# A change to a kernel

A Trainium2 kernel in raw Bass. Each change is traced through the code before it is run; then its result is given, and at the end why.

## The inputs

From the reference program:

~~~python
D_MODEL = 1024
BATCH = 1
SEQ = 256
DEPTH = 2
D_FF = 2816
N_NORMS = 6
EPS = 1e-6
HEAD_DIM = 64
CONV_CH = 512
CONV_K = 31
SWA_HQ = 8
SWA_HKV = 2
SWA_G = SWA_HQ // SWA_HKV
WINDOW = 128
BLK = 128
FOX_H = 16
AB_IN = 2 * CONV_CH + SWA_HQ * HEAD_DIM + 2 * SWA_HKV * HEAD_DIM
AB_OUT = CONV_CH + SWA_HQ * HEAD_DIM
FOX_IN = 3 * FOX_H * HEAD_DIM + FOX_H
FOX_OUT = FOX_H * HEAD_DIM
NEG = -1e30
CHUNK = 64
N_A_LAYERS = DEPTH // 2
N_B_LAYERS = DEPTH - N_A_LAYERS
A_HEADS = 8
A_DQK = D_MODEL // 16
A_DV = D_MODEL // 8
A_QK = A_HEADS * A_DQK
A_V = A_HEADS * A_DV
A_IN = 2 * A_QK + 2 * A_V + 2 * A_HEADS
B_HEADS = 16
B_DH = D_MODEL // B_HEADS
B_DIM = B_HEADS * B_DH
LEFT_CHUNKS = 8
BAND = (LEFT_CHUNKS + 1) * CHUNK
MAX_REL = 256
N_REL = 2 * MAX_REL + 1
D_FF_2 = -(-8 * D_MODEL // (3 * 256)) * 256
NEG_INIT = -1e30
_drawn_inputs = setup_inputs
def setup_inputs(seed=0):
    out = dict(first_inputs(seed))
    for name, value in second_inputs(seed + 1).items():
        if name != "x":
            out[name + "_2"] = value
    return out
def setup_inputs(seed=0):
    import zlib
    import numpy as np
    out = dict(_drawn_inputs(seed))
    spreads = {}
    factors = {'a_g_head_2': 4.106, 'b_rel_bias_2': 8.0, 'kv_norm_g_2': 5.711}
    for name, (base, spread) in spreads.items():
        noise = np.random.default_rng([zlib.crc32(name.encode()), seed]).standard_normal(out[name].shape)
        drawn = base * np.exp(spread * noise) if base else spread * noise
        out[name] = __import__('jax').numpy.asarray(drawn.astype(out[name].dtype))
    for name, factor in factors.items():
        out[name] = (out[name] * factor).astype(out[name].dtype)
    return out
~~~

## The kernel

This version passes the check below. Parts that the changes do not touch are left out, as marked.

~~~python
from contextlib import ExitStack
import concourse.bass as bass
from concourse import mybir
F32 = mybir.dt.float32
F32R = mybir.dt.float32r
BF16 = mybir.dt.bfloat16
ALU = mybir.AluOpType
ACT = mybir.ActivationFunctionType
AX_X = mybir.AxisListType.X
P = 128
S = 256
T = S // P
D = 1024
KB = D // P
# ... lines 15 to 21 left out
TAPS = 31
EPS = 1e-6
NEG = -1e30
DH = 64
# ... lines 26 to 29 left out
SWA, FOX, MLSTM, REL = range(4)
HEADS = {SWA: 8, FOX: 16, MLSTM: 8, REL: 16}
HEAD0 = {SWA: 0, FOX: 8, MLSTM: 24, REL: 32}
HEAD0_AUG = {FOX: 0, MLSTM: 16}
# ... lines 34 to 42 stand in the diff
    def add(kind, n_pieces=0, **more):
        nonlocal piece
        steps.append(dict(kind=kind, piece=piece, n=n_pieces, **more))
        piece += n_pieces
    def ffn(index, pre_g, post_g, block):
        add("pre", g=pre_g)
        add("ffn", 2 * NC + NC, index=index, block=block)
        add("post", g=post_g, scale=0.5)
    def mixer(kind, chunks, pre_g, post_g):
        add("pre", g=pre_g)
        for form, what, n in chunks:
            if form == "again":
                add("again", g=what)
            else:
                add("proj", n, mixer=kind, form=form, what=what)
        add("mix", mixer=kind)
        add("out", 4, mixer=kind)
        add("post", g=post_g, scale=1.0)
    ffn(0, ("norm_g", 0, 0), ("norm_g", 0, 1), 1)
    mixer(SWA, [("feature", "a0", 2), ("feature", "a1", 2), ("feature", "q0", 2), ("both", "kv", 1)],
# ... lines 63 to 65 left out
    mixer(FOX, [("token", "v0", 2), ("gates", "z", 0), ("token", "v1", 2), ("sums", "c", 0),
# ... lines 67 to 115 left out
def program(nc, A, out):
# ... lines 117 to 121 left out
    with ExitStack() as ctx:
        def sb(name, shape, dt=F32):
            return ctx.enter_context(nc.sbuf_tensor(name, shape, dt))
        def sem(name):
            return ctx.enter_context(nc.semaphore(name))
# ... lines 127 to 130 left out
        xn = sb("xn", [P, T, D])
        junk = sb("junk", [P, D])
        xt_hi = sb("xt_hi", [P, KB, S], F32R)
        xt_lo = sb("xt_lo", [P, KB, S], F32R)
# ... lines 135 to 141 left out
        epst = sb("epst", [P, 1])
# ... lines 143 to 159 left out
        head_rows = sb("head_rows", [P, 16])
        row_a = sb("row_a", [P, 1])
        row_b = sb("row_b", [P, 1])
# ... lines 163 to 173 left out
        o_gate = mx[:, 0:8, :].rearrange("p a b -> p (a b)").rearrange("p (t n) -> p t n", t=T)
# ... lines 175 to 179 left out
        z = sb("z", [P, T, 16])
        z_neg = sb("z_neg", [P, T, 16])
        z_exp = sb("z_exp", [P, T, 16])
        z_ln = sb("z_ln", [P, T, 16])
# ... lines 184 to 192 stand in the diff
        top = sb("top", [P, 48, T])
        ntop = sb("ntop", [P, 48, T])
        mass = sb("mass", [P, 48, T])
        mass2 = sb("mass2", [P, 48, T])
        em = sb("em", [P, 48, T])
        rmass = sb("rmass", [P, 48, T])
        hs_ms = sb("hs_ms", [P, T, 8])
        hs_r = sb("hs_r", [P, T, 8])
        ps = ctx.enter_context(nc.psum_tensor("ps", [P, 8, 512], F32))
# ... lines 202 to 205 left out
        def half_cols(v, t, half):
            return v[:, t, half * 512:(half + 1) * 512]
# ... lines 208 to 217 left out
        consts_made = sem("consts_made")
        dve_step = sem("dve_step")
        act_step = sem("act_step")
# ... lines 221 to 226 left out
        xt_hi_made = sem("xt_hi_made")
        xt_lo_made = sem("xt_lo_made")
# ... lines 229 to 238 left out
        lf_made = sem("lf_made")
        aug_made = sem("aug_made")
        zw_split = sem("zw_split")
        lf_step = sem("lf_step")
# ... lines 243 to 256 left out
        prob_made = sem("prob_made")
        prob_normed = sem("prob_normed")
        rmass_made = sem("rmass_made")
        prob_turned = sem("prob_turned")
        prob_t_made = sem("prob_t_made")
        o_made = sem("o_made")
# ... lines 263 to 269 stand in the diff
        def rows(w, k0, n, c0, width):
            return w[k0:k0 + n * P, bass.ds(c0, width)].rearrange("(k p) c -> p k c", p=P)
        def ffn_weights(s):
# ... lines 273 to 276 left out
        IN_W = {SWA: A["ab_w_in"][0], FOX: A["fox_w_in"][0], MLSTM: A["a_w_in_2"][0]}
        OUT_W = {SWA: A["ab_w_out"][0], FOX: A["fox_w_out"][0], MLSTM: A["a_w_out_2"][0],
                 REL: A["b_w_o_2"][0]}
        IN_COL = {(SWA, "a"): 0, (SWA, "q"): 2 * CH, (SWA, "kv"): 3 * CH,
                  (FOX, "q"): 0, (FOX, "k"): D, (FOX, "v"): 2 * D, (FOX, "z"): 3 * D,
                  (MLSTM, "q"): 0, (MLSTM, "k"): 512, (MLSTM, "v"): 1024, (MLSTM, "o"): 2048,
                  (MLSTM, "z"): 3072, (REL, "k"): 0, (REL, "v"): D, (REL, "q"): 0}
        def proj_source(s):
# ... lines 285 to 287 left out
            part, at = what[0], int(what[1])
            w = (A["w_kv_2"] if part in "kv" else A["b_w_q_2"][0]) if m == REL else IN_W[m]
            return w, IN_COL[m, part] + (256 if part == "a" else 512) * at
# ... lines 291 to 305 left out
        def chunks_before(s):
            return sum(1 for x in steps[:steps.index(s)] if x["kind"] == "proj")
        def out_half(s, n):
# ... lines 309 to 315 stand in the diff
            def piece(p, pairs, more=0):
                slot = p % RING
                if p >= RING or not isinstance(more, int):
# ... lines 319 to 333 left out
            def columns(w, c0, half):
                def pairs(r):
                    v = r[:, :].rearrange("p (k n) -> p k n", k=4)
                    return [(v[:, 2 * k:2 * k + 2, :], rows(w, half * 512 + 256 * k, 2, c0, 512))
                            for k in range(2)]
                return pairs
            def narrow(w, c0):
                def pairs(r):
                    v = r[:, :].rearrange("p (k n) -> p k n", k=8)
                    return [(v[:, 4 * k:4 * k + 4, :], rows(w, 512 * k, 4, c0, 256)) for k in range(2)]
                return pairs
            for s in steps:
# ... lines 346 to 360 left out
                elif s["kind"] == "proj" and s["n"]:
                    w, c0 = proj_source(s)
# ... lines 363 to 373 left out
                elif s["kind"] == "final":
                    for t in range(T):
                        sp.wait_ge(xn_made, 4 * n_pre + 2 * t + 2)
                        sp.dma_start(out[0, t * P:(t + 1) * P, :], xn[:, t, :]).then_inc(stored, 16)
            sp.wait_ge(stored, 16 * T)
        @block.gpsimd
        def _(pool):
            def spread(v, n=P):
                return v.partition_broadcast(n)
            def gate_columns(m):
                pool.dma_start(zw[:, :, :], rows(IN_W[m], 0, KB, IN_COL[m, "z"], 16)).then_inc(zw_landed, 16)
                bias = A["fox_b_f"][0] if m == FOX else A["a_b_gate_2"][0]
                pool.dma_start(z_bias[:, :], spread(bias)).then_inc(zw_landed, 16)
            n_const = 0
            def const(ins):
                nonlocal n_const
                n_const += 1
                ins.then_inc(consts_made, 1)
            def select(m, pattern, base, mult, fill, op=ALU.not_equal):
                pool.wait_ge(consts_made, n_const)
                const(nc.gpsimd.affine_select(out=m, in_=m, compare_op=op, fill=fill, base=base,
                                              pattern=pattern, channel_multiplier=mult))
            const(nc.gpsimd.memset(ident[:, :], 0.0))
            select(ident[:, :], [[-1, P]], 0, 1, 1.0)
            const(nc.gpsimd.memset(epst[:, :], EPS))
            const(nc.gpsimd.memset(eps4t[:, :], 4 * EPS))
# ... lines 400 to 413 left out
            const(nc.gpsimd.memset(ones[:, :], 1.0))
            const(nc.gpsimd.memset(mean_w[:, :], 1.0 / CH))
            const(nc.gpsimd.memset(upper[:, :], 1.0))
            select(upper[:, :], [[1, P]], 0, -1, 0.0, ALU.is_ge)
            const(nc.gpsimd.memset(flip[:, :], 0.0))
            select(flip[:, :], [[1, P]], 1 - P, 1, 1.0)
            const(nc.gpsimd.memset(ident_b[:, :], 0.0))
            select(ident_b[:, :], [[-1, P]], 0, 1, 1.0)
            const(nc.gpsimd.memset(causal_b[:, :], 0.0))
            select(causal_b[:, :], [[-1, P]], 0, 1, NEG, ALU.is_ge)
# ... lines 424 to 436 stand in the diff
                pool.wait_ge(consts_made, n_const)
                const(nc.gpsimd.tensor_scalar(alibi_b[:, h, :], dist[:, :], -2.0 ** -(h + 1), None, ALU.mult))
            heads_cols = [[0, 8], [-1, S]]
            select(alibi_b[:, :, :], heads_cols, P, 1, NEG, ALU.is_ge)
            select(alibi_b[:, :, :], [[0, 8], [1, S]], -1, -1, NEG, ALU.is_ge)
            const(nc.gpsimd.memset(qz[:, :, :], 0.0))
            const(nc.gpsimd.memset(lf[:, :, :], 0.0))
            const(nc.gpsimd.memset(ig[:, :, :], 0.0))
            const(nc.gpsimd.memset(a_pad[:, :, :], 0.0))
            assert n_const == N_CONST, n_const
            def lo(p):
                slot = p % RING
                pool.wait_ge(hi_made, p + 1)
                nc.gpsimd.tensor_tensor(w_lo[slot][:, :], raw[slot][:, :], w_hi[slot][:, :].bitcast(F32),
                                        ALU.subtract).then_inc(lo_pool, 1)
# ... lines 452 to 457 left out
            gate_columns(FOX)
            for u, s in enumerate(gained):
# ... lines 460 to 464 left out
                if u + 2 < len(gained):
                    ahead = gained[u + 2]
                    if ahead.get("loads") == MLSTM:
                        pool.wait_ge(zw_split, 2)
                        pool.wait_ge(lf_made, 1)
                        gate_columns(MLSTM)
# ... lines 471 to 477 stand in the diff
                    gain_load(u + 2)
                if s["kind"] == "pre" and steps[steps.index(s) + 1].get("mixer") == SWA:
                    for p in pool_pieces:
# ... lines 481 to 483 left out
        def _(act):
            n_step = 0
            def link(ins):
                nonlocal n_step
                n_step += 1
                ins.then_inc(act_step, 1)
            def linked():
                if n_step:
                    act.wait_ge(act_step, n_step)
# ... lines 493 to 499 left out
            def root(src, ln, dst, eps_tile, made):
                linked()
                link(nc.scalar.activation(ln, src, ACT.Ln, bias=eps_tile))
                linked()
                nc.scalar.activation(dst, ln, ACT.Exp, scale=-0.5).then_inc(made, 1)
            def post_square(s, t):
# ... lines 506 to 511 left out
                linked()
                if s["at_normed"]:
                    act.wait_ge(normed_y, 4 * (s["at_normed"] - 1) + 2 * t + 2)
                link(nc.scalar.activation(junk[:, :].rearrange("p (b n) -> p b n", b=2), y_bank(t),
                                          ACT.Square, scale=D ** -0.5 / s["scale"],
                                          accum_out=pssq[:, t:t + 1]))
                eps = epst if s["scale"] == 1.0 else eps4t
                root(pssq[:, t:t + 1], plnv[:, t:t + 1], prstd[:, t:t + 1], eps[:, 0:1], prstd_made)
            def pre_square(s, t):
                if s["post"]:
                    act.wait_ge(x_added, 4 * s["post"]["at"] + 2 * t + 2)
                else:
                    act.wait_ge(x_landed[t], 16)
                linked()
                link(nc.scalar.activation(junk[:, :], x[:, t, :], ACT.Square, scale=D ** -0.5,
# ... lines 527 to 538 stand in the diff
                    nc.scalar.copy(zw_hi[:, :, :], zw[:, :, :]).then_inc(zw_split, 1)
                p, post = s["piece"], s["post"]
                if s["kind"] == "final":
                    for t in range(T):
# ... lines 543 to 545 left out
                elif s["defer"]:
                    if post:
                        post_square(post, 0)
                        hi_upto(p + 1)
                        turn(s, 0)
                        post_square(post, 1)
                        turn(s, 1)
                    else:
                        turn(s, 0, 1)
                        hi_upto(p + 1)
                    pre_square(s, 0)
                    turn(s, 2, 3)
# ... lines 558 to 560 left out
                elif steps[steps.index(s) + 1]["mixer"] == SWA:
# ... lines 562 to 578 left out
            def ffn(s):
                f, p = s["index"], s["piece"]
                def silu(chunk, waits, banks=GU_LOOP):
                    for t in range(T):
# ... lines 583 to 585 left out
                        nc.scalar.activation(sg[:, t, :], ps[:, banks[t], 0:FC], ACT.Silu,
                                             scale=rstd[:, t:t + 1]).then_inc(silu_made, 1)
# ... lines 588 to 611 left out
            def proj(s):
# ... lines 613 to 665 left out
                if form == "gates":
                    act.wait_ge(lf_step, LF_STEPS * (m == MLSTM) + 2)
# ... lines 668 to 673 left out
            def mix(s):
                m = s["mixer"]
                H = HEADS[m]
                for i in range(H + 3):
                    n = HEAD0[m] + i
                    if i < H:
                        bank = i % (2 if m == MLSTM else 4)
                        act.wait_ge(top_made, n + 1)
                        if m == MLSTM:
                            nc.scalar.activation(em[:, n, :], ntop[:, n, :], ACT.Exp)
                        if m == SWA:
                            nc.scalar.activation(em[:, n, :], ntop[:, n, :], ACT.Exp, bias=sinks[:, i:i + 1])
                        for q in range(T):
                            cols = slice(P * q, P * q + P * (q + 1))
                            sums = {} if m == MLSTM else dict(accum_out=mass[:, n, q:q + 1])
                            done = nc.scalar.activation(prob[i % 3][:, cols], ps[:, bank, cols], ACT.Exp,
                                                        bias=ntop[:, n, q:q + 1], **sums)
                        done.then_inc(prob_made, 1)
                    if m == SWA and 0 <= i - 1 < H:
                        act.wait_ge(rmass_made, n)
                        for q in range(T):
                            cols = slice(P * q, P * q + P * (q + 1))
                            pr = prob[(i - 1) % 3][:, cols]
                            done = nc.scalar.activation(pr, pr, ACT.Copy, scale=rmass[:, n - 1, q:q + 1])
                        done.then_inc(prob_normed, 1)
# ... lines 699 to 709 stand in the diff
                            .then_inc(o_hi_made, 1)
                if m == SWA:
                    hi_upto(s["piece"] + RING)
                    twos = [slice(2 * g, 2 * g + 2) for g in range(2)]
                    for g, two in enumerate(twos):
                        act.wait_ge(centered, g + 1)
                        nc.scalar.activation(a_sq[:, two, :], a_in[:, two, :], ACT.Square).then_inc(squared, 1)
                    act.wait_ge(var_made, 1)
                    link(nc.scalar.activation(a_gate[:, 0, :], ps[:, 5, 0:S], ACT.Ln, bias=epst[:, 0:1]))
                    linked()
                    nc.scalar.activation(a_gate[:, 1, :], a_gate[:, 0, :], ACT.Exp, scale=-0.5)\
                        .then_inc(conv_rstd, 1)
                    nc.scalar.preload_act_table_set(SILU_TABLES)
                    for g, two in enumerate(twos):
                        act.wait_ge(conv_normed, g + 1)
                        for b in (2 * g, 2 * g + 1):
                            link(nc.scalar.activation(a_sq[:, b, :], a_in[:, b, :], ACT.Silu,
                                                      bias=conv_cols[:, b, TAPS + 2:TAPS + 3],
                                                      scale=conv_cols[:, b, TAPS + 1:TAPS + 2]))
                        linked()
# ... lines 730 to 750 stand in the diff
            nc.scalar.preload_act_table_set(TABLES)
            act.wait_ge(consts_made, 4)
            hi_upto(0)
            for s in steps:
# ... lines 755 to 757 left out
                elif k == "again":
                    turn(s, 0, 1, 2, 3)
# ... lines 760 to 764 left out
                elif k == "mix":
                    mix(s)
# ... lines 767 to 769 left out
        def _(dve):
            n_step = 0
            def link(ins):
                nonlocal n_step
                n_step += 1
                ins.then_inc(dve_step, 1)
            def linked():
                if n_step:
                    dve.wait_ge(dve_step, n_step)
            def lo(p, more=0):
# ... lines 780 to 783 left out
                nc.vector.tensor_tensor(w_lo[slot][:, :], raw[slot][:, :], w_hi[slot][:, :].bitcast(F32),
                                        ALU.subtract).then_inc(lo_made, 1)
# ... lines 786 to 790 left out
            def post_half(s, t, half):
# ... lines 792 to 801 left out
                nc.vector.scalar_tensor_tensor(out=half_cols(xn, t, half), in0=y, scalar=prstd[:, t:t + 1],
                                               in1=g[:, half * 512:(half + 1) * 512],
                                               op0=ALU.mult, op1=ALU.mult).then_inc(normed_y, 1)
                dve.wait_ge(normed_y, 4 * s["at_normed"] + 2 * t + half + 1)
                nc.vector.tensor_tensor(xh, xh, half_cols(xn, t, half), ALU.add).then_inc(x_added, 1)
            def pre_half(s, t, half):
                g = use_gain(s)[:, half * 512:(half + 1) * 512]
                if s["kind"] != "again":
# ... lines 810 to 813 left out
                if s.get("defer"):
                    ins = nc.vector.tensor_tensor(half_cols(xn, t, half), half_cols(x, t, half), g, ALU.mult)
                else:
                    dve.wait_ge(rstd_made, T * (s["stat"] + 1) - (T - 1 - t if s["kind"] != "again" else 0))
                    ins = nc.vector.scalar_tensor_tensor(
                        out=half_cols(xn, t, half), in0=half_cols(x, t, half), scalar=rstd[:, t:t + 1],
                        in1=g, op0=ALU.mult, op1=ALU.mult)
                ins.then_inc(xn_made, 1)
            def post_tile(s, t):
                for half in range(2):
                    post_half(s, t, half)
            def pre_tile(s, t):
# ... lines 826 to 837 stand in the diff
                    dve.wait_ge(zw_split, 2 * (s["loads"] == MLSTM) + 1)
                    nc.vector.tensor_tensor(zw_lo[:, :, :], zw[:, :, :], zw_hi[:, :, :].bitcast(F32),
                                            ALU.subtract).then_inc(zw_split, 1)
# ... lines 841 to 851 left out
                if s["defer"]:
                    both(0, 0)
                    both(0, 1)
                    turn(s, 0)
                    lo_upto(p)
                    both(1, 0)
                    turn(s, 1)
                    both(1, 1)
                    lo_upto(p + 1)
                    turn(s, 2, 3)
                elif steps[steps.index(s) + 1]["mixer"] == SWA:
# ... lines 863 to 867 left out
                else:
# ... lines 869 to 872 left out
                    again = steps[steps.index(s) + 5]
                    if again["kind"] == "again":
                        dve.wait_ge(turned, 4 * (s["turn"] + 1))
# ... lines 876 to 878 left out
            def ffn(s):
                f, p = s["index"], s["piece"]
                def hidden(at, banks=GU_LOOP):
                    for t in range(T):
                        dve.wait_ge(silu_made, at + t + 1)
                        nc.vector.scalar_tensor_tensor(out=hid[:, t, :], in0=ps[:, banks[t], FC:2 * FC],
                                                       scalar=rstd[:, t:t + 1], in1=sg[:, t, :],
                                                       op0=ALU.mult, op1=ALU.mult).then_inc(hid_made, 1)
                def rest(chunk, parts=(ht_hi, ht_lo), bank=HT_BANK):
                    dve.wait_ge(ht_hi_made, f * NC + chunk + 1)
                    nc.vector.tensor_tensor(parts[1][:, :, :], ps[:, bank, :].rearrange("p (k n) -> p k n", k=2),
                                            parts[0][:, :, :].bitcast(F32), ALU.subtract).then_inc(ht_lo_made, 1)
# ... lines 891 to 922 left out
            def proj(s):
# ... lines 924 to 926 left out
                if what[0] == "a":
                    group = int(what[1])
                    dve.wait_ge(proj_read, s["chunk"] + 1)
                    two = slice(2 * group, 2 * group + 2)
                    nc.vector.tensor_tensor(a_pad[:, two, TAPS - 1:], a_in[:, two, :], a_gate[:, two, :],
                                            ALU.mult).then_inc(a_made, 1)
                    dve.wait_ge(a_made, group + 1)
                    dve.wait_ge(conv_ready, 1)
                    if group == 0:
# ... lines 936 to 940 left out
                if form == "gates":
                    base = LF_STEPS * (m == MLSTM)
# ... lines 943 to 946 left out
                    ins.then_inc(lf_step, 1)
                    dve.wait_ge(lf_step, base + 1)
                    nc.vector.scalar_tensor_tensor(out=z_neg[:, :, :], in0=z[:, :, :], scalar=-1.0, in1=z[:, :, :],
# ... lines 950 to 956 stand in the diff
                        dve.wait_ge(lf_step, base + 4)
                    nc.vector.scalar_tensor_tensor(out=lf[:, :, 16:16 + n_f], in0=z[:, :, f0:16], scalar=0.0,
                                                   in1=z_ln[:, :, f0:16], op0=ALU.min, op1=ALU.subtract)\
# ... lines 960 to 971 stand in the diff
                        head_bias(m, i)
                if what in ("o0", "o1"):
                    dve.wait_ge(proj_read, s["chunk"] + 1)
                    at = 512 * int(what[1])
                    part = o_gate[:, :, at:at + 512]
                    dve.wait_ge(og_landed, 16)
                    for t in range(T):
                        link(nc.vector.tensor_tensor(part[:, t, :], part[:, t, :], og_gain[:, at:at + 512],
                                                     ALU.mult))
            def head_bias(m, i):
                nc.vector.tensor_scalar(aug_h[i % 2][:, :], aug_q[:, :], head_rows[:, i:i + 1], None,
                                        ALU.mult).then_inc(aug_made, 1)
            def mix(s):
                m = s["mixer"]
                H = HEADS[m]
                for i in range(H + 3):
                    n = HEAD0[m] + i
                    if i < H:
                        bank = i % (2 if m == MLSTM else 4)
                        dve.wait_ge(scores_made, n + 1)
                        nc.vector.reduce_max(top[:, n, 0:1], ps[:, bank, 0:P], AX_X)
                        link(nc.vector.reduce_max(top[:, n, 1:2], ps[:, bank, P:3 * P], AX_X))
                        linked()
                        if m == SWA:
                            ins = nc.vector.tensor_scalar(ntop[:, n, :], top[:, n, :], sinks[:, i:i + 1], -1.0,
                                                          ALU.max, ALU.mult)
                        else:
                            ins = nc.vector.tensor_scalar(ntop[:, n, :], top[:, n, :], -1.0, None, ALU.mult)
                        ins.then_inc(top_made, 1)
                        if m in (FOX, MLSTM) and i + 2 < H:
                            head_bias(m, i + 2)
                    if 0 <= i - 1 < H:
# ... lines 1004 to 1020 stand in the diff
                        nc.vector.tensor_tensor(xt_lo[:, kb, :], ps[:, 6 + (j // 2) % 2, 0:S],
                                                xt_hi[:, kb, :].bitcast(F32), ALU.subtract).then_inc(o_lo_made, 1)
# ... lines 1023 to 1040 stand in the diff
                if m == MLSTM:
                    for q in range(T):
                        cols = slice(P * q, P * q + P * (q + 1))
                        ins = nc.vector.scalar_tensor_tensor(out=pr[:, cols], in0=ps[:, 2 + i % 2, cols],
                                                             scalar=1.0, in1=pr[:, cols], op0=ALU.mult,
                                                             op1=ALU.mult, accum_out=mass[:, n, q:q + 1])
                    ins.then_inc(prob_normed, 1)
                    dve.wait_ge(prob_normed, n + 1)
                    link(nc.vector.scalar_tensor_tensor(out=mass2[:, n, :], in0=mass[:, n, :], scalar=-1.0,
                                                        in1=mass[:, n, :], op0=ALU.mult, op1=ALU.max))
                    linked()
                    link(nc.vector.tensor_tensor(top[:, n, :], mass2[:, n, :], em[:, n, :], ALU.max))
                    linked()
                    link(nc.vector.reciprocal(rmass[:, n, :], top[:, n, :]))
                    return
                total = mass
                if m == SWA:
                    link(nc.vector.tensor_tensor(mass2[:, n, :], mass[:, n, :], em[:, n, :], ALU.add))
                    linked()
                    total = mass2
                ins = nc.vector.reciprocal(rmass[:, n, :], total[:, n, :])
                if m == SWA:
                    ins.then_inc(rmass_made, 1)
                    return
                link(ins)
                linked()
# ... lines 1067 to 1070 left out
            def conv_end():
# ... lines 1072 to 1084 left out
                for g, two in enumerate(twos):
                    dve.wait_ge(conv_hi, g + 1)
                    nc.vector.tensor_tensor(xt_lo[:, two, :], a_sq[:, two, :], xt_hi[:, two, :].bitcast(F32),
                                            ALU.subtract).then_inc(conv_lo, 1)
            for s in steps:
                k = s["kind"]
                if k in ("pre", "final"):
                    if k == "pre" and s["stat"] == 1:
                        dve.wait_ge(consts_made, N_CONST)
                    norms(s)
                elif k == "again":
                    turn(s, 0, 1, 2, 3)
# ... lines 1097 to 1101 left out
                elif k == "mix":
                    mix(s)
# ... lines 1104 to 1106 left out
        def _(pe):
# ... lines 1108 to 1113 left out
            def split(p, more=0):
                made, count = lo_count(p)
                pe.wait_ge(made, count + more)
            def x_blocks(kb, t):
# ... lines 1118 to 1133 stand in the diff
                w = [v[p % RING] for v in (w_hi, w_lo)]
                for k in range(4):
                    kb = 4 * half + k
                    cols = slice(512 * k, 512 * (k + 1))
                    ins = three(o, *x_blocks(kb, t), w[0][:, cols], w[1][:, cols], kb == ends[0], kb == ends[1])
                return ins
            def first_product(s, banks, tile0):
                p, pre = s["piece"], steps[steps.index(s) - 1]
                turn_at = 4 * s["after_turn"]
                for g in range(4):
                    t, half = g // 2, g % 2
                    pe.wait_ge(xt_lo_made, turn_at + g + 1)
# ... lines 1146 to 1152 left out
                    if t == 0:
                        turn(pre, 2 + half)
# ... lines 1155 to 1218 left out
            def proj(s):
# ... lines 1220 to 1225 left out
                pe.wait_ge(xt_lo_made, 4 * (s["after_turn"] + 1))
# ... lines 1227 to 1241 left out
                elif form == "sums":
                    pe.wait_ge(lf_made, 1 + (m == MLSTM))
# ... lines 1244 to 1283 left out
            def scores(m, i, n):
                H = HEADS[m]
                bank = i % (2 if m == MLSTM else 4)
# ... lines 1287 to 1291 left out
                elif i >= 4:
                    pe.wait_ge(prob_made, n - 3)
# ... lines 1294 to 1296 left out
                for q in range(T):
# ... lines 1298 to 1307 left out
                    if m == SWA:
                        ins = mm(o, ident_b[:, :], alibi_b[:, i, P * (1 - q):S], start=False, stop=True)
                    elif m == FOX:
                        mm(o, aug_h[i % 2][:, qs], aug_k[:, 0:P * (q + 1)], start=False, stop=False)
                        ins = mm(diagonal, ident_b[:, :], causal_b[:, :], start=False, stop=True)
                    else:
                        mm(diagonal, mx[:, i, 0:P], flip[:, :], start=False, stop=False)
                        if q == 1:
                            mm(ps[:, bank, P:2 * P], mx[:, i, P:S], flip[:, :], start=False, stop=False)
                        ins = mm(diagonal, ident_b[:, :], chunk_b[:, :], start=False, stop=True)
                ins.then_inc(scores_made, 1)
            def mix(s):
                m = s["mixer"]
                H = HEADS[m]
                pe.wait_ge(proj_read, chunks_before(s) - (m != SWA))
                if m == REL:
                    pe.wait_ge(rel_landed, 16)
                for i in range(H + 3):
                    n = HEAD0[m] + i
                    if i < H:
                        scores(m, i, n)
                    j = i - 3
                    if j >= 0:
                        pe.wait_ge(prob_t_made, n - 3 + 1)
# ... lines 1332 to 1338 stand in the diff
                            nc.tensor.matmul(bank[:, P:S], seg(1), v(0), start=True, stop=False)
                            ins = nc.tensor.matmul(bank[:, P:S], seg(2), v(1), start=False, stop=True)
                        else:
                            if j >= 4 and j % 2 == 0:
                                pe.wait_ge(o_lo_made, O_PAIR0[m] + j // 2 - 1)
                            c0 = (j // 4 if m == SWA else j) * DH
                            r = slice(64 * (j % 2), 64 * (j % 2) + 64)
                            v = lambda kt_: vt[:, kt_, c0:c0 + DH]
                            bank = ps[r, 6 + (j // 2) % 2, :]
                            nc.tensor.matmul(bank[:, 0:P], v(0), seg(0), start=True, stop=True)
                            nc.tensor.matmul(bank[:, P:S], v(0), seg(1), start=True, stop=False)
                            ins = nc.tensor.matmul(bank[:, P:S], v(1), seg(2), start=False, stop=True)
                        ins.then_inc(o_made, 1)
                    if 0 <= i - 2 < H:
# ... lines 1353 to 1356 left out
                        if k >= 2:
                            pe.wait_ge(prob_t_made, n - 2 - 1)
                        for g in range(3):
# ... lines 1360 to 1365 stand in the diff
                        out_piece(s["out"], i - H)
                if m == SWA:
                    pe.wait_ge(o_lo_made, O_PAIR0[m] + HEADS[m] // 2)
                    out_piece(s["out"], 0)
                    for t, (made, bank, src) in enumerate(((mean_made, 4, acc), (var_made, 5, a_sq))):
                        for b in range(CB):
# ... lines 1372 to 1374 left out
                                pe.wait_ge(squared, b // 2 + 1)
                            ins = nc.tensor.matmul(ps[:, bank, 0:S], mean_w[:, :], src[:, b, :], start=b == 0,
                                                   stop=b == CB - 1)
# ... lines 1378 to 1384 stand in the diff
                for t in tiles:
                    ins = half_product(ps[:, 2 * t + n, :], q, half, t, (4 * half, None))
                if t == T - 1:
                    ins.then_inc(piece_used, 1)
            def out_(s):
# ... lines 1390 to 1397 stand in the diff
                    pe.wait_ge(o_lo_made, O_PAIR0[m] + HEADS[m] // 2)
                q, half = s["piece"] + 2, out_half(s, 2)
                for t, n in ((0, 0), (0, 1), (1, 0), (1, 1)):
# ... lines 1401 to 1407 left out
            pe.wait_ge(consts_made, 2)
            for s in steps:
                k = s["kind"]
                if k == "pre":
                    turn(s, 0, 1)
                    if steps[steps.index(s) + 1].get("mixer") == SWA:
                        turn(s, 2, 3)
                elif k == "again":
                    pe.wait_ge(proj_read, chunks_before(s) - 1)
                    turn(s, 0, 1, 2, 3)
# ... lines 1418 to 1421 left out
                elif k == "mix":
                    pe.wait_ge(consts_made, N_CONST)
                    mix(s)
# ... lines 1425 to 1446 left out
~~~

## The check

Each version is built for the chip and then run in the instruction-level simulator with its race detector on. The run must end, and the outputs must be finite and agree with the reference within bounds. A version can fail by a data race, a semaphore race, a deadlock, NaN or inf, wrong values, a read of memory that it has not written, or a refusal by the build. The simulator fills memory that was never written with NaN and refuses most reads of bytes that still belong to an earlier tile.

## Change 1, to the kernel above

~~~diff
--- before.py
+++ after.py
@@ -34,9 +34,9 @@
 O_PAIR0 = {SWA: 0, FOX: 4, REL: 12}
 O_BLOCK = {SWA: 4, FOX: 0, REL: 0}
 GATES = {FOX: 0, MLSTM: 2}
-LF_STEPS = 3
+LF_STEPS = 4
 MAX_REL_1 = 256
-N_CONST = 39
+N_CONST = 47
 TAPS_AT = (7, 0, 0, 2, 2, 2, 2, 1, 2, 2, 2, 2)
 def plan():
     steps, piece = [], 0
@@ -184,9 +184,11 @@
         lf = sb("lf", [P, T, P])
         ig = sb("ig", [P, T, P])
         c_rows = sb("c_rows", [P, S])
-        aug_q = sb("aug_q", [P, S])
-        aug_k = sb("aug_k", [P, S])
-        aug_h = [sb(f"aug_h{i}", [P, S]) for i in range(2)]
+        c_part = sb("c_part", [P, S], BF16)
+        c_parts = sb("c_parts", [P, S], BF16)
+        aug_q = sb("aug_q", [P, S], BF16)
+        aug_k = sb("aug_k", [P, S], BF16)
+        aug_h = [sb(f"aug_h{i}", [P, S], BF16) for i in range(2)]
         sinks = sb("sinks", [P, 8])
         prob = [shared[:, i * 3 * P:(i + 1) * 3 * P] for i in range(3)]
         prob_t = [shared[:, i * 3 * P:(i + 1) * 3 * P] for i in range(3, 5)]
@@ -263,7 +265,7 @@
         o_hi_made = sem("o_hi_made")
         o_lo_made = sem("o_lo_made")
         hs_made = sem("hs_made")
-        hs_sum = sem("hs_sum")
+        hs_sq = sem("hs_sq")
         hs_gated = sem("hs_gated")
         hs_rstd = sem("hs_rstd")
         stored = sem("stored")
@@ -309,7 +311,11 @@
             return (n // 2) ^ (s["mixer"] == SWA)
         def half_of(s):
             return 4 * (s["chunk"] % 2)
-        n_z_ln, n_hs_sq = [], []
+        n_z_ln = []
+        def group_place(s, g):
+            if s["kind"] == "mix":
+                return g % 2, g // 2, g + 2 * (g >= 2)
+            return g // 2, g % 2, g + 4 * (s["kind"] != "again")
         block = ctx.enter_context(nc.Block())
         @block.sync
         def _(sp):
@@ -424,13 +430,19 @@
             const(nc.gpsimd.memset(chunk_b[:, :], 0.0))
             select(chunk_b[:, 64:P], [[0, 64]], -64, 1, NEG, ALU.is_ge)
             const(nc.gpsimd.memset(head_rows[:, :], 0.0))
-            select(head_rows[:, :], [[-1, 16]], 0, 1, 1.0)
-            select(head_rows[:, :], [[-1, 16]], -16, 1, 1.0)
-            const(nc.gpsimd.memset(row_a[:, :], 1.0))
-            select(row_a[:, :], [[0, 1]], 15, -1, 0.0, ALU.is_ge)
-            const(nc.gpsimd.memset(row_b[:, :], 1.0))
-            select(row_b[:, :], [[0, 1]], 31, -1, 0.0, ALU.is_ge)
-            select(row_b[:, :], [[0, 1]], -16, 1, 0.0, ALU.is_ge)
+            for group in range(3):
+                select(head_rows[:, :], [[-1, 16]], -32 * group, 1, 1.0)
+                select(head_rows[:, :], [[-1, 16]], -32 * group - 16, 1, 1.0)
+            const(nc.gpsimd.memset(row_a[:, :], 0.0))
+            const(nc.gpsimd.memset(row_b[:, :], 0.0))
+            pool.wait_ge(consts_made, n_const)
+            const(nc.gpsimd.memset(row_b[0:96, :], 1.0))
+            pool.wait_ge(consts_made, n_const)
+            for group in range(3):
+                const(nc.gpsimd.memset(row_a[32 * group:32 * group + 16, :], 1.0))
+                pool.wait_ge(consts_made, n_const)
+                const(nc.gpsimd.memset(row_b[32 * group:32 * group + 16, :], 0.0))
+                pool.wait_ge(consts_made, n_const)
             const(nc.gpsimd.iota(dist[:, :], pattern=[[-1, S]], base=P, channel_multiplier=1,
                                  allow_small_or_imprecise_dtypes=True))
             for h in range(8):
@@ -471,7 +483,7 @@
                         pool.wait_ge(x_added, 4 * ahead["post"]["at"])
                         pool.dma_start(og_gain, spread(A["a_g_head_2"][0])).then_inc(og_landed, 16)
                     if ahead.get("loads") == REL:
-                        pool.wait_ge(hs_gated, T)
+                        pool.wait_ge(hs_made, T * HEADS[MLSTM])
                         table = A["b_rel_bias_2"]
                         pool.dma_start(mx[:, :, :], bass.AP(table.tensor, table.offset + MAX_REL_1 - (P - 1),
                                                             [[1, P], [N_REL, 16], [1, S]])).then_inc(rel_landed, 16)
@@ -527,12 +539,11 @@
                                           accum_out=ssq[:, t:t + 1]))
                 root(ssq[:, t:t + 1], lnv[:, t:t + 1], rstd[:, t:t + 1], epst[:, 0:1], rstd_made)
             def turn(s, *groups):
-                bank0 = 0 if s["kind"] == "again" else 4
                 for g in groups:
-                    t, half = g // 2, g % 2
+                    t, half, bank = group_place(s, g)
                     act.wait_ge(turned, 4 * s["turn"] + g + 1)
                     nc.scalar.copy(xt_hi[:, 4 * half:4 * half + 4, t * P:(t + 1) * P],
-                                   ps[:, bank0 + g, :].rearrange("p (k n) -> p k n", k=4)).then_inc(xt_hi_made, 1)
+                                   ps[:, bank, :].rearrange("p (k n) -> p k n", k=4)).then_inc(xt_hi_made, 1)
             def norms(s):
                 if s.get("loads") in (FOX, MLSTM):
                     act.wait_ge(zw_landed, 32 * (1 + (s["loads"] == MLSTM)))
@@ -699,11 +710,15 @@
                     if 0 <= i - 2 < H:
                         act.wait_ge(prob_turned, n - 2 + 1)
                         nc.scalar.copy(prob_t[i % 2][:, :], ps[:, 4 + i % 2, 0:3 * P]).then_inc(prob_t_made, 1)
-                    if i == (H if m in (FOX, REL) else H + 2):
+                    if i == (H + 2 if m == SWA else H):
                         hi_upto(s["piece"] + RING - 1)
-                    if i == H + 1 and m in (FOX, REL):
+                    if i == (H + 2 if m == MLSTM else H + 1) and m != SWA:
                         hi_upto(s["piece"] + RING)
                     j = i - 3
+                    if m == MLSTM and j >= 0:
+                        head_squares(j, n - 3)
+                    if m == MLSTM and i == H:
+                        turn(s, 0, 1)
                     if m != MLSTM and j > 0 and j % 2:
                         act.wait_ge(o_made, n - 3 + 1)
                         nc.scalar.copy(xt_hi[:, O_BLOCK[m] + j // 2, :], ps[:, 6 + (j // 2) % 2, 0:S])\
@@ -730,21 +745,27 @@
                         nc.scalar.copy(xt_hi[:, two, :], a_sq[:, two, :]).then_inc(conv_hi, 1)
                     nc.scalar.preload_act_table_set(TABLES)
                 if m == MLSTM:
-                    for t in range(T):
-                        if t == 0:
-                            act.wait_ge(hs_made, T * H)
-                        else:
-                            act.wait_ge(hs_sum, 1)
-                        linked()
-                        link(nc.scalar.activation(junk[:, :], xn[:, t, :], ACT.Square))
-                        n_hs_sq.append(n_step)
-                        act.wait_ge(hs_sum, t + 1)
-                        link(nc.scalar.activation(hs_ms[:, t, :], hs_ms[:, t, :], ACT.Ln, bias=epst[:, 0:1],
-                                                  scale=1.0 / P))
-                        linked()
-                        nc.scalar.activation(hs_r[:, t, :], hs_ms[:, t, :], ACT.Exp, scale=-0.5)\
-                            .then_inc(hs_rstd, 1)
-                    turn(s, 0, 1, 2, 3)
+                    turn(s, 2, 3)
+            def head_squares(j, n):
+                act.wait_ge(hs_made, T * (j + 1))
+                if j == 0:
+                    linked()
+                if j >= 4:
+                    act.wait_ge(hs_sq, j - 3)
+                for t in range(T):
+                    part = 2 * (j % 4) + t
+                    ins = nc.scalar.activation(junk[:, part * P:(part + 1) * P], ps[:, 6 + j % 2, t * P:(t + 1) * P],
+                                               ACT.Square, scale=rmass[:, n, t:t + 1],
+                                               accum_out=hs_ms[:, t, j:j + 1])
+                ins.then_inc(hs_sq, 1)
+                if j % 4 == 3:
+                    act.wait_ge(hs_sq, j + 1)
+                    four = slice(j - 3, j + 1)
+                    link(nc.scalar.activation(hs_ms[:, :, four], hs_ms[:, :, four], ACT.Ln, bias=epst[:, 0:1],
+                                              scale=1.0 / P))
+                    linked()
+                    nc.scalar.activation(hs_r[:, :, four], hs_ms[:, :, four], ACT.Exp, scale=-0.5)\
+                        .then_inc(hs_rstd, 1)
             def out_(s):
                 hi_upto(s["piece"] + 4)
             act.dma_start(x[:, 0, :], A["x"][0, 0:P, :]).then_inc(x_landed[0], 16)
@@ -826,12 +847,11 @@
                 for half in range(2):
                     pre_half(s, t, half)
             def turn(s, *groups):
-                bank0 = 0 if s["kind"] == "again" else 4
                 for g in groups:
-                    t, half = g // 2, g % 2
+                    t, half, bank = group_place(s, g)
                     dve.wait_ge(xt_hi_made, 4 * s["turn"] + g + 1)
                     place = (slice(None), slice(4 * half, 4 * half + 4), slice(t * P, (t + 1) * P))
-                    nc.vector.tensor_tensor(xt_lo[place], ps[:, bank0 + g, :].rearrange("p (k n) -> p k n", k=4),
+                    nc.vector.tensor_tensor(xt_lo[place], ps[:, bank, :].rearrange("p (k n) -> p k n", k=4),
                                             xt_hi[place].bitcast(F32), ALU.subtract).then_inc(xt_lo_made, 1)
             def norms(s):
                 if s.get("loads") in (FOX, MLSTM):
@@ -950,7 +970,9 @@
                                                    op0=ALU.mult, op1=ALU.min).then_inc(lf_step, 1)
                     if m == MLSTM:
                         nc.vector.memset(lf[:, :, 0:32], 0.0).then_inc(lf_step, 1)
-                        nc.vector.tensor_copy(ig[:, :, 0:8], z[:, :, 0:8]).then_inc(lf_step, 1)
+                        for group in range(3):
+                            ins = nc.vector.tensor_copy(ig[:, :, 32 * group:32 * group + 8], z[:, :, 0:8])
+                        ins.then_inc(lf_step, 1)
                     n_f, f0 = (16, 0) if m == FOX else (8, 8)
                     dve.wait_ge(act_step, n_z_ln[m == MLSTM])
                     if m == MLSTM:
@@ -960,12 +982,26 @@
                         .then_inc(lf_step, 1)
                     dve.wait_ge(lf_step, base + 3 + 2 * (m == MLSTM))
                     nc.vector.tensor_scalar(lf[:, :, 0:n_f], lf[:, :, 16:16 + n_f], -1.0, None, ALU.mult)\
-                        .then_inc(lf_made, 1)
+                        .then_inc(lf_step, 1)
+                    dve.wait_ge(lf_step, base + 4 + 2 * (m == MLSTM))
+                    nc.vector.tensor_copy(lf[:, :, 32:64], lf[:, :, 0:32])
+                    nc.vector.tensor_copy(lf[:, :, 64:96], lf[:, :, 0:32]).then_inc(lf_made, 1)
                 if form == "sums":
                     dve.wait_ge(proj_read, s["chunk"] + 1)
-                    link(nc.vector.tensor_scalar(aug_q[:, :], c_rows[:, :], row_b[:, 0:1], row_a[:, 0:1],
+                    link(nc.vector.tensor_copy(c_parts[:, :], c_rows[:, :]))
+                    linked()
+                    link(nc.vector.tensor_tensor(c_rows[:, :], c_rows[:, :], c_parts[:, :], ALU.subtract))
+                    linked()
+                    link(nc.vector.tensor_copy(c_part[:, :], c_rows[:, :]))
+                    linked()
+                    link(nc.vector.tensor_tensor(c_rows[:, :], c_rows[:, :], c_part[:, :], ALU.subtract))
+                    linked()
+                    link(nc.vector.tensor_copy(c_parts[32:64, :], c_part[32:64, :]))
+                    link(nc.vector.tensor_copy(c_parts[64:96, :], c_rows[64:96, :]))
+                    linked()
+                    link(nc.vector.tensor_scalar(aug_q[:, :], c_parts[:, :], row_b[:, 0:1], row_a[:, 0:1],
                                                  ALU.mult, ALU.add))
-                    nc.vector.tensor_scalar(aug_k[:, :], c_rows[:, :], row_a[:, 0:1], row_b[:, 0:1],
+                    nc.vector.tensor_scalar(aug_k[:, :], c_parts[:, :], row_a[:, 0:1], row_b[:, 0:1],
                                             ALU.mult, ALU.add)
                     linked()
                     for i in range(2):
@@ -1004,17 +1040,22 @@
                         normalise(m, i - 1, n - 1)
                     if m == SWA:
                         taps(1, sum(TAPS_AT[:i + 1]), sum(TAPS_AT[:i + 2]))
-                    if i == (H if m in (FOX, REL) else H + 2):
+                    if i == (H + 2 if m == SWA else H):
                         lo_upto(s["piece"] + RING - 1)
-                    if i == H + 1 and m in (FOX, REL):
+                    if i == (H + 2 if m == MLSTM else H + 1) and m != SWA:
                         lo_upto(s["piece"] + RING)
                     j = i - 3
                     if m == MLSTM and j >= 0:
                         dve.wait_ge(o_made, n - 3 + 1)
                         for t in range(T):
-                            nc.vector.tensor_scalar(xn[:, t, j * P:(j + 1) * P],
-                                                    ps[:, 6 + j % 2, t * P:(t + 1) * P],
-                                                    rmass[:, n - 3, t:t + 1], None, ALU.mult).then_inc(hs_made, 1)
+                            nc.vector.scalar_tensor_tensor(
+                                out=xn[:, t, j * P:(j + 1) * P], in0=ps[:, 6 + j % 2, t * P:(t + 1) * P],
+                                scalar=rmass[:, n - 3, t:t + 1], in1=o_gate[:, t, j * P:(j + 1) * P],
+                                op0=ALU.mult, op1=ALU.mult).then_inc(hs_made, 1)
+                        if j == 4:
+                            gated(0)
+                        if i == H:
+                            turn(s, 0, 1)
                     elif m != MLSTM and j > 0 and j % 2:
                         dve.wait_ge(o_hi_made, O_PAIR0[m] + j // 2 + 1)
                         kb = O_BLOCK[m] + j // 2
@@ -1023,18 +1064,15 @@
                 if m == SWA:
                     conv_end()
                 if m == MLSTM:
-                    for t in range(T):
-                        dve.wait_ge(act_step, n_hs_sq[t])
-                        nc.vector.reduce_sum(hs_ms[:, t, :], junk[:, :].rearrange("p (h n) -> p h n", h=8), AX_X)\
-                            .then_inc(hs_sum, 1)
-                        dve.wait_ge(hs_rstd, t + 1)
-                        by_head = xn[:, t, :].rearrange("p (h n) -> p h n", h=8)
-                        link(nc.vector.tensor_tensor(by_head, by_head,
-                                                     hs_r[:, t, :].unsqueeze(2).to_broadcast([P, 8, P]), ALU.mult))
-                        linked()
-                        nc.vector.tensor_tensor(xn[:, t, :], xn[:, t, :], o_gate[:, t, :], ALU.mult)\
-                            .then_inc(hs_gated, 1)
-                    turn(s, 0, 1, 2, 3)
+                    gated(1)
+                    turn(s, 2, 3)
+            def gated(half):
+                dve.wait_ge(hs_made, T * 4 * (half + 1))
+                dve.wait_ge(hs_rstd, half + 1)
+                for t in range(T):
+                    by_head = half_cols(xn, t, half).rearrange("p (h n) -> p h n", h=4)
+                    r = hs_r[:, t, 4 * half:4 * half + 4].unsqueeze(2).to_broadcast([P, 4, P])
+                    nc.vector.tensor_tensor(by_head, by_head, r, ALU.mult).then_inc(hs_gated, 1)
             def normalise(m, i, n):
                 dve.wait_ge(prob_made, n + 1)
                 pr = prob[i % 3]
@@ -1118,16 +1156,15 @@
                 place = (slice(None), kb, slice(t * P, (t + 1) * P))
                 return xt_hi[place], xt_lo[place]
             def turn(s, *groups):
-                bank0 = 0 if s["kind"] == "again" else 4
                 for g in groups:
-                    t, half = g // 2, g % 2
+                    t, half, bank = group_place(s, g)
                     if s["kind"] == "mix":
-                        pe.wait_ge(hs_gated, t + 1)
+                        pe.wait_ge(hs_gated, g + 1)
                     else:
                         pe.wait_ge(xn_made, 4 * s["at"] + g + 1)
                     for k in range(4):
                         c0 = (4 * half + k) * P
-                        ins = nc.tensor.transpose(ps[:, bank0 + g, k * P:(k + 1) * P], xn[:, t, c0:c0 + P],
+                        ins = nc.tensor.transpose(ps[:, bank, k * P:(k + 1) * P], xn[:, t, c0:c0 + P],
                                                   ident[:, :])
                     ins.then_inc(turned, 1)
             def half_product(o, p, half, t, ends=(0, KB - 1)):
@@ -1332,7 +1369,7 @@
                         seg = lambda g: prob_t[j % 2][:, g * P:(g + 1) * P]
                         if m == MLSTM:
                             if j >= 2:
-                                pe.wait_ge(hs_made, T * (j - 1))
+                                pe.wait_ge(hs_sq, j - 1)
                             v = lambda kt_: vt[:, kt_, j * P:(j + 1) * P]
                             bank = ps[:, 6 + j % 2, :]
                             nc.tensor.matmul(bank[:, 0:P], seg(0), v(0), start=True, stop=True)
@@ -1360,6 +1397,12 @@
                             ins = nc.tensor.transpose(ps[:, 4 + k % 2, g * P:(g + 1) * P],
                                                       prob[k % 3][:, g * P:(g + 1) * P], ident[:, :])
                         ins.then_inc(prob_turned, 1)
+                    if m == MLSTM and i == H:
+                        pe.wait_ge(prob_made, HEAD0[m] + H)
+                        turn(s, 0, 1)
+                    if m == MLSTM and i > H:
+                        pe.wait_ge(xt_lo_made, 4 * s["turn"] + 2)
+                        out_piece(s["out"], i - H - 1)
                     if m in (FOX, REL) and i in (H, H + 1):
                         pe.wait_ge(prob_made, HEAD0[m] + i - 1)
                         pe.wait_ge(o_lo_made, O_PAIR0[m] + 4)
@@ -1378,7 +1421,7 @@
                         ins.then_inc(made, 1)
                         out_piece(s["out"], 1, [t])
                 if m == MLSTM:
-                    turn(s, 0, 1, 2, 3)
+                    turn(s, 2, 3)
             def out_piece(s, n, tiles=range(T)):
                 q, half = s["piece"] + n, out_half(s, n)
                 split(q)
@@ -1390,8 +1433,6 @@
                 m = s["mixer"]
                 if m == MLSTM:
                     pe.wait_ge(xt_lo_made, 4 * (s["after_turn"] + 1))
-                    out_piece(s, 0)
-                    out_piece(s, 1)
                 elif m == SWA:
                     pe.wait_ge(conv_lo, 2)
                 else:
~~~

### Trace

1. Inventory, in diff order.
- Constants: `LF_STEPS` 3→4, `N_CONST` 39→47.
- Buffers: new BF16 `c_part` and `c_parts`. `aug_q`, `aug_k` and `aug_h` become BF16.
- Semaphores: `hs_sum` gives way to `hs_sq`. The list `n_hs_sq` goes.
- `group_place` supplies (t, half, bank). A mix uses banks 0, 1, 4, 5.
- Pool: `head_rows`, `row_a` and `row_b` are repeated at partitions 0, 32, 64. The REL table DMA into `mx` waits on `hs_made`.
- ACT: turn banks, earlier `hi_upto`, `head_squares`, and the turn split in two.
- DVE: `ig` and `lf` replicas, a three-part split of `c_rows`, a fused gate product, `gated(half)`, earlier `lo_upto`.
- PE: `hs_sq` guards banks 6/7. A turn stands at i=H, and `out_piece` 0 and 1 at i=H+1 and H+2.

2. Constant count. Removed: 2 head selects, `row_a` memset and select, `row_b` memset and two selects, 7 in all. Added: 6 head selects, two zero memsets, `row_b[0:96]`, and 6 in the loop, 15 in all. 39-7+15=47, which agrees. Each overlapping `row_b` write follows `pool.wait_ge(consts_made, n_const)`. `row_a` is zeroed before the same waits. Start partitions are 0, 32 and 64. Rows 96 to 127 stay 0 in both.

3. `lf_step` values.
- FOX: z=1, z_neg=2, lf[16:32]=3, lf[0:16]=4. The waits are 3 and then 4, and the copies end with `lf_made`=1.
- MLSTM, base 4: z=5, z_neg=6, memset=7, ig=8, lf[16:24]=9, lf[0:8]=10. The waits are `base + 4`=8, then 9, then 10.
- ACT waits 4+2=6, which is z_neg.
- The copies of 0:32 read columns set by the Pool memset, the DVE memset or the two products, all waited for. The count holds. The first two `ig` copies and the first `lf` copy have no increment, but a later DVE instruction's increment stands behind them.

4. Does the three-part split keep the decay exact? `c_parts`=bf16(c), `c_rows`-=`c_parts`, `c_part`=bf16(rest), `c_rows`-=`c_part`. Rows 32:64 then take `c_part`, and rows 64:96 take the last rest. Each RAW pair has `linked()` between. The two partition copies write disjoint rows and are both linked before `aug_q`. With `row_a`=1 on 32g..32g+15 and `row_b`=1 on 32g+16..32g+31, `head_rows[:, i]` keeps rows 32g+i and 32g+16+i. The product is the sum over g of part_k + part_q, about 24 bits, with factors of 1. Both `mm` operands are BF16, so the visible FOX pair is consistent. The MLSTM decay matmul and the c_rows copy are left out. `aug_k` carries no link, but the `aug_made` increments come after it in DVE order. SBUF shrinks: four tiles lose 512 bytes each and two gain 512 each.

5. Banks 6/7. PE at j writes bank 6+j%2 after `hs_sq` >= j-1, meaning head j-2 is squared. ACT squared it only after `hs_made` >= T*(j-1), so DVE's read is finished too. Trip j=2 waits 1, j=5 waits 4, j=7 waits 6. ACT and DVE never read one bank together, since ACT waits `hs_made` T*(j+1) for that head. This bank is clean.

6. Is `rmass` visible for the last head? DVE writes head 7's reciprocal at i=8 and reads it at i=10 with no `linked()` between. The read waits `o_made` for head 7. PE issued that matmul after `hs_sq` >= 6, hence after `hs_made` 12. Those increments come from j=5 at i=8, behind the reciprocal in DVE order. The removed `hs_made` wait on PE is thus replaced by a chain through ACT. The ACT read of `rmass` follows `hs_made`.

7. `junk` and statistics. Parts 2*(j%4)+t cover 0..7, 1024 columns. j=4 waits `hs_sq` 1 and j=7 waits 4, so the earlier writer of each part is complete. j=0 uses `linked()`. At j=3 and j=7 all accumulators are waited for with `hs_sq, j + 1`. `Ln` is linked, then `Exp` raises `hs_rstd` to 1 and 2. The square uses the ungated hs*rmass, while xn holds hs*rmass*o_gate. The per-head rstd commutes with the gate, so the value is the old one. The later `pre_square` waits on a link that follows all the squares.

8. `gated(0)` at j=4 (i=7) waits `hs_made` 8 and `hs_rstd` 1. ACT raises the latter at i=6. It writes columns 0..511, t=0 then 1, giving `hs_gated` 1 and 2. `group_place` gives g=0→(0,0,bank 0), g=1→(1,0,1), g=2→(0,1,4), g=3→(1,1,5), and PE waits g+1. Order and place match. `gated(1)` gives 3 and 4.

9. Bank reuse at i=8. PE waits `prob_made` for all eight heads before transposing into 0 and 1, so every score read is over. `out_piece(0)` writes banks 0 and 2, and `out_piece(1)` banks 1 and 3, after `xt_lo_made` 4*turn+2. DVE produces that count behind `normalise` of head 7, the last reader of bank 3; head 6 read bank 2 before it. Pieces 0 and 1 use half 0, k blocks 0..3, exactly groups 0 and 1 for both t. Banks 4 and 5 for groups 2 and 3 were last read by the copies to `prob_t`, which PE awaited at j=7. `xt_hi` is overwritten only after `turned`, behind all projection matmuls on PE.

10. Deadlock at i=8..10.
- PE i=8: o_5 needs `hs_sq` 4 (ACT i=6). The turn needs `gated(0)` (DVE i=7).
- ACT i=8: `prob_t` copy, `hi_upto`, squares of head 5 (DVE i=8, whose `lo_upto` needs that `hi_upto`), then the turn.
- DVE i=8: its turn needs ACT's turn.
- PE i=9: o_6 and the head 7 transposes come before waiting on `xt_lo_made`. ACT's i=9 copy needs only those transposes.
- ACT i=10: `hi_upto(piece + RING)` needs early pieces used. PE supplies piece 0 at i=9, and piece 1 at i=10 behind `hs_sq` 6, from ACT i=8. No cycle appears. The bodies of `hi_upto` and `lo_upto` are left out.
- `out_` no longer repeats pieces 0 and 1, so `piece_used` still rises once each.

11. REL table DMA. `o_gate` is a view of `mx`, and its last reads are the fused products. `hs_made` 16 is the last of them, and `gated` no longer reads `o_gate`. The `og_gain` product on `o_gate` was linked, and mix calls `linked()` at i=0 before the first read. Other aliases inside `mx` are not printed.

12. Removed names: the printed code has no remaining wait on `hs_sum` or `n_hs_sq`. The fused product takes one PSUM and one SBUF tensor plus an SBUF scalar on VectorE, which the Trainium skill's PSUM page permits.

13. Weighing. No fault was found. The riskiest new access is `out_piece` writing banks 0..3 inside the head loop. It is closed by `pe.wait_ge(xt_lo_made, 4 * s["turn"] + 2)` together with `pe.wait_ge(prob_made, HEAD0[m] + H)`. The remaining doubt is in unseen lines: the ring helpers, the MLSTM decay matmul and the `mx` aliases. The forecast is that the version passes.

Verdict before the run: it passes the check (chance of passing: 86 in 100).

### Result

The version passed the check.

## Why change 1 passed

A near version failed with a data race:

~~~text
RaceCondition: Serialization hazard (Pool instruction with Q7 core 0 writing SBUF partitions 32-47 then Pool instruction with Q7 core 2 writing SBUF partitions 32-47): the earlier instruction is Pool instruction #36 and engine Pool is only synchronized with Pool instructions through #32 when the current instruction issues; two Q7 cores both reading, or both writing, the same 16 SBUF partitions at the same time can corrupt data and hang the Pool engine (seen on trn2 hardware). Make the Pool engine wait for the earlier instruction's completion before it issues the current one.
Earlier instruction:
[cut]
~~~

From that version to this one:

~~~diff
--- before.py
+++ after.py
@@ -441,5 +441,7 @@
             for group in range(3):
                 const(nc.gpsimd.memset(row_a[32 * group:32 * group + 16, :], 1.0))
+                pool.wait_ge(consts_made, n_const)
                 const(nc.gpsimd.memset(row_b[32 * group:32 * group + 16, :], 0.0))
+                pool.wait_ge(consts_made, n_const)
             const(nc.gpsimd.iota(dist[:, :], pattern=[[-1, S]], base=P, channel_multiplier=1,
                                  allow_small_or_imprecise_dtypes=True))
~~~

The rule comes from the message: two Pool instructions must not let different Q7 cores write the same 16 partitions unless the first has completed. Cores are counted from the operand's start partition, so `row_a[32 * group:32 * group + 16, :]` and its `row_b` twin put core 0 on partitions 32-47 (group 1) and 64-79 (group 2). The following `iota` into `dist[:, :]` starts at 0, so core 2 writes 32-47 and core 4 writes 64-79. Different tensors do not matter.

The last `pool.wait_ge(consts_made, n_const)` in the loop orders all six memsets before the `iota`. The wait before the loop does the same between `row_b[0:96, :]`, where core 2 has 32-47, and the offset memsets.

The near version lacks both loop waits. Its message names core 0, then core 2, on 32-47. It does not name the operands: the pair is likely the group 1 `row_b` memset and the `iota`. The sync point #32 and earlier #36 fit if #32 is `row_b[0:96, :]` and waits are not numbered. In the kernel before the change the corresponding instructions took full tiles from partition 0, so each core kept its own partitions. A version keeping only the final loop wait was not run.

On a chip. No chip run of this version is shown, and a pass in the simulator leaves that open.

The trace in hindsight. The forecast was right. Recounted: 39-7+15=47, `lf_step` reaches 4 and then 10, and the group banks are 0, 1, 4, 5.

Steps 5 to 10 carried the forecast by closing bank and semaphore order. Step 2 is where the near version breaks. It noted "Start partitions are 0, 32 and 64" and checked only overlapping `row_a` and `row_b` writes; it never set the last memset against the `iota` on another tensor, so the real Pool risk stayed open.

Steps 4, 10, 11 and 13 leaned on unseen lines: the MLSTM decay matmul, the bodies of `hi_upto` and `lo_upto`, and the `mx` aliases. The pass settles those doubts for this check only.

To carry over. When Pool compute instructions gain an operand that starts above partition 0, map each Q7 core from that start, and look for a completion wait between it and neighbouring Pool instructions whose other cores touch the same 16 partitions, even in another tensor.
